# A change to a kernel

A Trainium2 kernel in raw Bass. Each change is traced through the code before it is run; then its result is given, and at the end why.

## The inputs

From the reference program:

~~~python
D_MODEL = 1024
BATCH = 1
SEQ = 256
DEPTH = 1
RMS_EPS = 1e-6
NEG_BIG = -1e30
TINY = 1e-20
HG_HEADS = 4
HG_DK = 128
HG_DV = 128
HG_CHUNK = 64
MOBA_HEADS = 4
MOBA_DH = 128
MOBA_BLOCK = 256
MOBA_TOPK = 3
MOBA_Q_CHUNK = 32
DSA_HEADS = 4
DSA_DH = 128
DSA_KV_RANK = 256
IDX_HEADS = 8
IDX_DIM = 64
DSA_TOPK_MAX = 256
DSA_Q_BLOCK = 128
REL_BUCKETS = 32
REL_MAX_DIST = 2048
N_BRANCH = 3
D_FF = ((8 * D_MODEL // 3 + 255) // 256) * 256
HG_W = HG_HEADS * HG_DV
MOBA_W = MOBA_HEADS * MOBA_DH
DSA_W = DSA_HEADS * DSA_DH
IN_SIZES = (HG_HEADS * HG_DK, HG_HEADS * HG_DK, HG_W, HG_W,
            MOBA_W, MOBA_W, MOBA_W,
            DSA_W, DSA_KV_RANK,
            IDX_HEADS * IDX_DIM, IDX_DIM, IDX_HEADS,
            N_BRANCH * D_MODEL)
IN_WIDTH = sum(IN_SIZES)
kernel_name = 'hybrid_hgrn2_moba_dsa_gated_block'
_drawn_inputs = setup_inputs
def setup_inputs(seed: int = 0) -> dict:
    key = jax.random.key(seed)
    ks = jax.random.split(key, 24)
    f32 = jnp.float32
    def nrm(k, shape, scale):
        return jax.random.normal(k, shape, f32) * scale
    def gain(k, shape):
        return 1.0 + 0.05 * jax.random.normal(k, shape, f32)
    return {
        'x': nrm(ks[0], (BATCH, SEQ, D_MODEL), 1.0),
        'w_in': nrm(ks[1], (DEPTH, D_MODEL, IN_WIDTH), D_MODEL ** -0.5),
        'pre_mix_norm': gain(ks[2], (DEPTH, D_MODEL)),
        'post_mix_norm': gain(ks[3], (DEPTH, D_MODEL)),
        'pre_ffn_norm': gain(ks[4], (DEPTH, D_MODEL)),
        'post_ffn_norm': gain(ks[5], (DEPTH, D_MODEL)),
        'hg_lb_logits': nrm(ks[6], (DEPTH, HG_HEADS * HG_DK), 0.5),
        'hg_norm_w': gain(ks[7], (DEPTH, HG_DV)),
        'dsa_kv_norm': gain(ks[8], (DEPTH, DSA_KV_RANK)),
        'dsa_w_uk': nrm(ks[9], (DEPTH, DSA_KV_RANK, DSA_HEADS, DSA_DH), DSA_KV_RANK ** -0.5),
        'dsa_w_uv': nrm(ks[10], (DEPTH, DSA_KV_RANK, DSA_HEADS, DSA_DH), DSA_KV_RANK ** -0.5),
        'idx_k_norm_w': gain(ks[11], (DEPTH, IDX_DIM)),
        'idx_k_norm_b': nrm(ks[12], (DEPTH, IDX_DIM), 0.02),
        'rel_bias': nrm(ks[13], (REL_BUCKETS, MOBA_HEADS + DSA_HEADS), 0.5),
        'w_branch_a': nrm(ks[14], (DEPTH, HG_W, D_MODEL), HG_W ** -0.5),
        'w_branch_b': nrm(ks[15], (DEPTH, MOBA_W, D_MODEL), MOBA_W ** -0.5),
        'w_branch_c': nrm(ks[16], (DEPTH, DSA_W, D_MODEL), DSA_W ** -0.5),
        'w_out': nrm(ks[17], (DEPTH, D_MODEL, D_MODEL), D_MODEL ** -0.5),
        'w_ffn_in': nrm(ks[18], (DEPTH, D_MODEL, 2 * D_FF), D_MODEL ** -0.5),
        'w_ffn_out': nrm(ks[19], (DEPTH, D_FF, D_MODEL), D_FF ** -0.5),
    }
def setup_inputs(seed=0):
    import zlib
    import numpy as np
    out = dict(_drawn_inputs(seed))
    spreads = {}
    factors = {'dsa_kv_norm': 2.813, 'hg_norm_w': 3.543}
    for name, (base, spread) in spreads.items():
        noise = np.random.default_rng([zlib.crc32(name.encode()), seed]).standard_normal(out[name].shape)
        drawn = base * np.exp(spread * noise) if base else spread * noise
        out[name] = __import__('jax').numpy.asarray(drawn.astype(out[name].dtype))
    for name, factor in factors.items():
        out[name] = (out[name] * factor).astype(out[name].dtype)
    return out
~~~

## The kernel

This version passes the check below. Parts that the changes do not touch are left out, as marked.

~~~python
from contextlib import ExitStack
import concourse.bass as bass
import numpy as np
from concourse import mybir
F32 = mybir.dt.float32
F32R = mybir.dt.float32r
U8 = mybir.dt.uint8
ALU = mybir.AluOpType
ACT = mybir.ActivationFunctionType
AX = mybir.AxisListType
P = 128
D = 1024
S = 256
TT = S // P
KT = D // P
H = 4
# ... lines 17 to 19 left out
RT = RK // P
# ... lines 21 to 27 left out
BUCKETS, TW, SKEW = 32, 384, 16
# ... lines 29 to 34 left out
def plan_blocks():
    blocks = [(n, KT, w) for n, _, w in IN_BLOCKS]
    for c in range(2):
        blocks += [(f"gate{b}{c}", KT, 512) for b in BRANCHES]
        blocks += [(f"branch{b}{c}", H, 512) for b in BRANCHES]
    blocks += [(f"out{c}", KT, 512) for c in range(2)]
    for j in range(DFF // 512):
        blocks += [(f"fg{j}", KT, 512), (f"fu{j}", KT, 512)]
    blocks += [("fgu", KT, 512)]
# ... lines 44 to 46 left out
BLOCKS = plan_blocks()
BLOCK = {n: b for b, (n, _, _) in enumerate(BLOCKS)}
def plan_units():
    units = []
    for b, (name, n, w) in enumerate(BLOCKS):
        if name == "out0":
            units += [(b + c, kt + k, w) for kt in (0, n // 2) for c in range(2) for k in range(0, n // 2, 2)]
        elif name != "out1":
            units += [(b, kt, w) for kt in range(0, n, 2)]
        if name == "dq":
            units += [(BLOCK["uk"], 0, HW), (BLOCK["uv"], 0, HW)]
    return units[:-2]
UNITS = plan_units()
OFFSETS = [int(v) for v in np.cumsum([0] + [P * 2 * w for _, _, w in UNITS])]
LAST_UNIT = {BLOCKS[b][0]: u for u, (b, _, _) in enumerate(UNITS)}
# ... lines 62 to 70 stand in the diff
                                          "mkT0", "mkT1", "ml0", "ml1", "ml2", "L64", "L128",
                                          "mP0", "mP1", "mP2", "ho0", "ho1", "mO0", "mO1", "yaT0", "yaT1",
                                          "mT0", "mT1", "mT2", "mT3", "h2T00", "h2T01", "h2T10", "h2T11"]
        + [f"fT{i}" for i in range(FT // 2)])
JOB = {n: m for m, n in enumerate(JOBS)}
INDEXER = [(0, (0, 2, 4, 6)), (0, (1, 3, 5, 7)), (1, (0, 2)), (1, (4, 6)), (1, (1, 3)), (1, (5, 7))]
def bias_runs():
    n = np.arange(S)
    half = BUCKETS // 2
    nf = np.maximum(n, half).astype(np.float32)
    large = half + (np.log(nf / half) / np.log(2048 / half) * (BUCKETS - half)).astype(np.int32)
    return np.where(n < half, n, np.minimum(large, BUCKETS - 1))
def constants():
    eye = np.eye(P, dtype=np.float32)
    i, j = np.arange(P)[None, :], np.arange(P)[:, None]
    levels = np.stack([((i // (2 * s)) == (j // (2 * s)))[:, np.arange(P) // s % 2 == 1] & ((j // s) % 2 == 0)
                       for s in LEVELS], 1).astype(np.float32)
    hot = np.zeros((BUCKETS + 1, TW), np.float32)
    bucket = bias_runs()
    for m in range(TW):
        dist = S - 1 - m
        hot[bucket[dist] if dist >= 0 else BUCKETS, m] = 1.0
# ... lines 93 to 99 stand in the diff
        def sb(name, shape, dt=F32, stack=ctx):
            return stack.enter_context(nc.sbuf_tensor(name, shape, dt))
        def sem(name):
            return ctx.enter_context(nc.semaphore(name))
        ring = ExitStack()
        raw = sb("raw", [P, RING, 1024], stack=ring)
        ring.close()
        wl = sb("wl", [P, RING, 1024], F32R)
        wh = sb("wh", [P, SPLIT, 1024], F32R)
        hTh = sb("hTh", [P, KT, S], F32R)
        hTl = sb("hTl", [P, KT, S], F32R)
        eye = sb("eye", [P, P])
        cols = sb("cols", [P, NCOLS])
        st = sb("st", [P, 160])
        post = sb("post", [P, D])
        tmp = sb("tmp", [P, 2, 512])
        sig = sb("sig", [P, 3, TT, 512])
        yh = [sb(f"yh{b}", [P, H, S], F32R) for b in range(3)]
        yl = [sb(f"yl{b}", [P, H, S], F32R) for b in range(3)]
        early = ExitStack()
        x0 = sb("x0", [P, TT, D], stack=early)
# ... lines 121 to 124 left out
        ckvT = sb("ckvT", [P, RT, S], stack=early)
        ikT = sb("ikT", [P, S], stack=early)
        ckvh, ckvl = yh[0][:, 0:RT], yl[0][:, 0:RT]
        hqT = sb("hqT", [P, H, S], stack=early)
        iqT = hqT
        kT = sb("kT", [P, H, S], stack=early)
        pre = sb("pre", [P, H, S], stack=early)
        suf = sb("suf", [P, H, S], stack=early)
        att = [sb(f"att{i}", [P, H, S], stack=early) for i in range(2)]
        tri = sb("tri", [P, H, TW], stack=early)
        qT = sb("qT", [P, H, S], stack=early)
        kcT = sb("kcT", [P, H, S], stack=early)
        vc = sb("vc", [P, TT, HW], stack=early)
        mv = sb("mv", [P, TT, HW], stack=early)
# ... lines 139 to 144 stand in the diff
        relu = tmp
        score = sb("score", [P, TW], stack=early)
        work = sb("work", [P, TW], stack=early)
        rel8 = score[0:2 * H]
        hot = work[0:BUCKETS + 1]
# ... lines 150 to 160 left out
        mTh = sb("mTh", [P, KT, S], F32R, stack=merging)
        mTl = sb("mTl", [P, KT, S], F32R, stack=merging)
# ... lines 163 to 165 left out
        merging.close()
        fT_h = sb("fTh", [P, FT, S], F32R, stack=late)
        fT_l = sb("fTl", [P, FT, S], F32R, stack=late)
        late.close()
        bank = [ctx.enter_context(nc.psum_tensor(f"bank{b}", [P, 512], F32)) for b in range(8)]
# ... lines 171 to 181 stand in the diff
        rel_row, rel_stored, bias_loaded = sem("rel_row"), sem("rel_stored"), sem("bias_loaded")
        act_step, dve_step, pool_step = sem("act_step"), sem("dve_step"), sem("pool_step")
        names = """
            ckv_high ckv_low ckv_ready down_mean down_rstd down_squares exp_done fT_high final_ready
            gates_ready h2_high h2_input h2_rstd hT_high hT_ready hg_sig ik_ready ik_rstd ik_squares
            lat_rstd lat_squares lb_delta level_built logits_max mT_high merged o_rstd o_squares
            o_sums one_exp out_mean out_rstd out_squares out_sums prob_ready relu_used score_ready
            silu_last stored x1_ready x1_squares x_rstd x_squares y_high
        """.split()
        s = {n: sem(n) for n in names}
        def block_bank(name, t):
            n = BLOCK[name]
            return 2 * (n % 2) + t, n // 2
# ... lines 195 to 197 left out
        def wait_block(eng, name, t):
            b, n = block_bank(name, t)
            eng.wait_ge(bank_full[b], n + 1)
            return bank[b]
        def wait_job(eng, name):
            b, n = job_bank(name)
            eng.wait_ge(bank_full[b], n + 1)
            return bank[b]
        def block_read(name, t):
            b, n = block_bank(name, t)
            return bank_read[b], n + 1
        def job_read(name):
            b, n = job_bank(name)
            return bank_read[b], n + 1
        def after_job(eng, name):
            eng.wait_ge(*job_read(name))
        def after_block(eng, name):
            eng.wait_ge(*block_read(name, TT - 1))
        def wait_unit_used(eng, u):
            b, kt, _ = UNITS[u]
            name, n_kt, _ = BLOCKS[b]
            if kt + 2 == n_kt:
                if name in ("uk", "uv"):
                    wait_job(eng, "kc1" if name == "uk" else "vc1")
                else:
                    wait_block(eng, name, TT - 1)
            else:
                eng.wait_ge(unit_used, NOT_LAST[u])
        X_SS, X_RS, LAT_SS, LAT_RS, IK_MEAN, IK_SS, IK_RS = 0, 2, 4, 6, 8, 10, 12
# ... lines 227 to 229 left out
        OUT_P, OUT_SS, OUT_RS, X1_SS, X1_RS = 92, 96, 98, 100, 102
        DN_P, DN_SS, DN_RS = 104, 108, 110
        HALF, RMS_TMP, ZERO = 112, 120, 130
        def col(name, i=0):
            a = COLS[name][0] + i
            return cols[:, a:a + 1]
        def stat(i, n=1):
            return st[:, i:i + n]
        tri3 = tri[:]
        prob3 = prob[:].rearrange("p (h k) -> p h k", h=H)
        probT3 = probT[:].rearrange("p (h k) -> p h k", h=H)
        lvl3 = lvl[:].rearrange("p (l k) -> p l k", l=len(LEVELS))
        def half_kt(ap, t, j):
# ... lines 243 to 266 stand in the diff
                    sp.dma_start(scratch.rearrange("(h p m) -> h p m", h=2 * H, p=SKEW), rows).then_inc(rel_stored, 16)
                if BIAS_LOAD <= u < BIAS_LOAD + P // SKEW:
                    if u == BIAS_LOAD:
                        sp.wait_ge(rel_stored, 16)
                    q = (u - BIAS_LOAD) * SKEW
                    skewed = bass.AP(scratch.tensor, P - 1 - q, [[TW - 1, SKEW], [SKEW * TW, 2 * H], [1, S]])
                    sp.dma_start(bias[q:q + SKEW], skewed).then_inc(bias_loaded, 16)
                if u == FIRST_UNIT["branch11"] - 1:
                    sp.wait_ge(s["merged"], 4)
                    sp.dma_start(x1[:], x_rows).then_inc(x1_loaded, 16)
                    sp.dma_start(wf, pre_ffn.to_broadcast([P, D])).then_inc(x1_loaded, 16)
                if u == LAST_UNIT["down0"]:
                    sp.wait_ge(s["x1_ready"], TT)
                    sp.dma_start(post[:], post_ffn.to_broadcast([P, D])).then_inc(post_loaded, 16)
            y_rows = out.rearrange("o (t p) d -> p (o t) d", p=P)
            for t in range(TT):
                for c in range(2):
                    sl = slice(c * 512, (c + 1) * 512)
                    sp.wait_ge(s["final_ready"], 2 * t + c + 1)
                    sp.dma_start(y_rows[:, t, sl], mo[:, t, sl]).then_inc(s["stored"], 16)
            sp.wait_ge(s["stored"], 16 * 2 * TT)
        @block.scalar
        def _(act):
            last = [None]
            n_steps = [0]
            next_unit = [0]
            def did(ins, semaphore=None, value=None):
                if semaphore is None:
                    n_steps[0] += 1
                    semaphore, value = act_step, n_steps[0]
                ins.then_inc(semaphore, 1)
                last[0] = (semaphore, value)
            def settle():
                act.wait_ge(*last[0])
            def high_until(u_end):
# ... lines 302 to 343 stand in the diff
            def stage_copy(name, slot, w, src_units):
                high_until(src_units)
                act.wait_ge(s["x_rstd"], 1)
                for t in range(TT):
                    ps = wait_block(act, name, t)
                    did(act.activation(stage[:, slot, t, 0:w], ps[:, 0:w], ACT.Copy, scale=stat(X_RS + t)), *block_read(name, t))
            stage_copy("lat", 0, 512, LAST_UNIT["lat"] + 4)
            for t in range(TT):
                settle()
                did(act.activation(relu[:, 0, 0:RK], stage[:, 0, t, 0:RK], ACT.Square, accum_out=stat(LAT_SS + t)), s["lat_squares"], t + 1)
            stage_copy("idx", 1, 328, LAST_UNIT["idx"] + 4)
            def copy_jobs(jobs, dst):
                for i, name in enumerate(jobs):
                    ps = wait_job(act, name)
                    did(act.activation(dst(i), ps[:, 0:512], ACT.Copy), *job_read(name))
            def flat(ap, i):
                return ap[:, 2 * i:2 * i + 2, :].rearrange("p h t -> p (h t)")
            high_until(12)
            after_job(act, "ckvT")
            did(act.activation(ckvh, ckvT[:], ACT.Copy), s["ckv_high"], 1)
            high_until(13)
            copy_jobs(["iqT0"], lambda i: flat(iqT, 0))
            high_until(15)
            copy_jobs(["iqT1"], lambda i: flat(iqT, 1))
            stage_copy("dq", 2, 512, 17)
            copy_jobs(["kc0", "kc1"], lambda i: flat(kcT, i))
            high_until(18)
            copy_jobs(["vc0", "vc1"], lambda i: vc[:, i, :])
            for i in range(6):
                high_until(19 + i // 2)
# ... lines 374 to 376 left out
                did(act.activation(relu[:, i % 2], ps[:, 0:512], ACT.Relu, scale=DI ** -0.5), *job_read(f"ix{i}"))
            stage_copy("hf", 0, 512, 21)
            high_until(22)
            copy_jobs(["dqT0", "dqT1"], lambda i: flat(qT, i))
            high_until(24)
            for i in range(2):
                ps = wait_job(act, f"hfT{i}")
                did(act.activation(flat(pre, i), ps[:, 0:512], ACT.Sigmoid))
                did(act.activation(flat(kT, i), ps[:, 0:512], ACT.Sigmoid, scale=-1.0), *job_read(f"hfT{i}"))
            wait_job(act, "ikT")
            stage_copy("hq", 1, 512, 25)
            high_until(27)
            copy_jobs(["hqT0", "hqT1"], lambda i: flat(hqT, i))
            high_until(29)
            def exps(k):
                act.wait_ge(s["logits_max"], k + 1)
                for t in range(TT):
                    for h in range(H):
                        i = 8 * k + t * H + h
                        row = prob3[:, h, 0:P] if t == 0 else prob3[:, h, P:TW]
                        ins = act.activation(row, row, ACT.Exp, bias=stat(NMAX + i), accum_out=stat(SUM + i))
# ... lines 398 to 480 left out
            for t in range(TT):
                settle()
                act.wait_ge(s["x1_ready"], TT)
                did(act.activation(mo[:, t, :], x1[:, t, :], ACT.Square, accum_out=stat(X1_SS + t)), s["x1_squares"], t + 1)
            def silu(name, j, w):
# ... lines 486 to 488 left out
                for t in range(TT):
                    ps = wait_block(act, name, t)
                    ins = act.activation(fg[:, j % 2, t, 0:w], ps[:, 0:w], ACT.Silu, scale=stat(X1_RS + t))
# ... lines 492 to 495 left out
            def f_high(j, n):
                for i in range(2 * j, 2 * j + n):
                    ps = wait_job(act, f"fT{i}")
                    did(act.activation(fT_h[:, 2 * i:2 * i + 2, :].rearrange("p k t -> p (k t)"), ps[:, 0:512], ACT.Copy),
                        s["fT_high"], i + 1)
            for j in range(5):
                if j:
                    high_until(LAST_UNIT[f"fu{j - 1}"] + 6)
                    f_high(j - 1, 2)
                high_until(LAST_UNIT[f"fg{j}"] + 4)
                silu(f"fg{j}", j, 512)
            high_until(LAST_UNIT["fu4"] + 6)
            f_high(4, 2)
            high_until(LAST_UNIT["fgu"] + 4)
            silu("fgu", 5, 256)
            high_until(LAST_UNIT["fgu"] + 7)
            f_high(5, 1)
            for c in range(2):
                high_until(LAST_UNIT[f"down{c}"] + 4)
                for t in range(TT):
                    ps = wait_block(act, f"down{c}", t)
                    settle()
                    did(act.activation(tmp[:, t], ps[:, 0:512], ACT.Square, scale=ROOT, accum_out=stat(DN_P + 2 * t + c)),
                        s["down_squares"], 2 * c + t + 1)
        @block.vector
        def _(dve):
            last = [None]
            n_steps = [0]
            next_unit = [0]
            def did(ins, semaphore=None, value=None):
                if semaphore is None:
                    n_steps[0] += 1
                    semaphore, value = dve_step, n_steps[0]
                ins.then_inc(semaphore, 1)
                last[0] = (semaphore, value)
            def settle():
                if last[0] is not None:
                    dve.wait_ge(*last[0])
            def low_until(u_end):
# ... lines 535 to 575 stand in the diff
            settle()
            did(dve.tensor_tensor(stat(OML, H), stat(OML, H), stat(ONE, H), ALU.mult))
            settle()
            did(dve.tensor_tensor(stat(LB, H), stat(OML, H), stat(OML, H), ALU.subtract))
            settle()
            did(dve.tensor_scalar(stat(OML, H), stat(LB, H), -1.0, 1.0, ALU.mult, ALU.add))
            low_until(6)
            ps = wait_job(dve, "rel")
            did(dve.tensor_copy(rel8, ps[0:2 * H, 0:TW]), *job_read("rel"))
            low_until(9)
            dve.wait_ge(s["lat_rstd"], 1)
            for t in range(TT):
                did(dve.tensor_scalar(stage[:, 0, t, 0:RK], stage[:, 0, t, 0:RK], stat(LAT_RS + t), None, ALU.mult),
                    s["ckv_ready"], t + 1)
            low_until(11)
            ps = wait_job(dve, "ckvT")
            a = COLS["kv_norm"][0]
            did(dve.tensor_tensor(ckvT[:], heads(ps[:], RT), cols[:, a:a + RT].rearrange("p (k o) -> p k o", o=1).to_broadcast([P, RT, S]), ALU.mult),
                *job_read("ckvT"))
            low_until(12)
            dve.wait_ge(s["ckv_high"], 1)
            did(dve.tensor_tensor(ckvl, ckvT[:], ckvh.bitcast(F32), ALU.subtract), s["ckv_low"], 1)
            after_block(dve, "idx")
            ik = stage[:, 1, :, 256:256 + DI]
            did(dve.tensor_reduce(stat(IK_MEAN, 2), ik, AX.X, ALU.add))
            settle()
            did(dve.tensor_scalar(stat(IK_MEAN, 2), stat(IK_MEAN, 2), -1.0 / DI, None, ALU.mult))
            settle()
            for t in range(TT):
                did(dve.tensor_scalar(ikc[:, t], stage[:, 1, t, 256:256 + DI], stat(IK_MEAN + t), None, ALU.add))
            did(dve.tensor_scalar(iws[:], stage[:, 1, :, 256 + DI:256 + DI + NI], NI ** -0.5, None, ALU.mult))
            settle()
            did(dve.tensor_tensor(ikn[:, :, 0:DI], ikc[:], ikc[:], ALU.mult))
            settle()
            did(dve.tensor_reduce(stat(IK_SS, 2), ikn[:, :, 0:DI], AX.X, ALU.add), s["ik_squares"], 1)
# ... lines 611 to 613 left out
            for t in range(TT):
                for c in range(2):
                    did(dve.tensor_scalar(ikn[:, t, c * DI:(c + 1) * DI], ikc[:, t], stat(IK_RS + t), None, ALU.mult),
                        s["ik_ready"], 2 * t + c + 1)
            low_until(16)
            ps = wait_job(dve, "ikT")
            did(dve.tensor_scalar(ikT[:], ps[:, 0:S], col("ik_w"), col("ik_b"), ALU.mult, ALU.add), *job_read("ikT"))
# ... lines 621 to 623 left out
            def add_heads(i):
                after_job(dve, f"ix{i}")
# ... lines 626 to 649 left out
            for r in range(NKEEP // 8):
                src = score if r == 0 else work
# ... lines 652 to 671 left out
            def logits(pre_, k, head0):
                for i in range(3):
                    ps = wait_job(dve, f"{pre_}l{i}")
                    if i == 0:
                        bs = bias[:, head0:head0 + H, P:S]
                        dst = prob3[:, :, 0:P]
                        src = heads(ps[:])
                    else:
# ... lines 680 to 682 left out
                        src = heads(ps[:], 2)
# ... lines 684 to 710 left out
            def level(i):
# ... lines 712 to 716 left out
                for t in range(TT):
                    upper = tri3[:, :, 2 * P * t:2 * P * t + P].rearrange("p h (g two k) -> p h g two k", two=2, k=w)[:, :, :, 1, :]
                    src = ps[:, t * S:(t + 1) * S].rearrange("p (h g k) -> p h g k", h=H, k=w)
# ... lines 720 to 821 left out
            def weigh(t, c):
                sl = slice(c * 512, (c + 1) * 512)
# ... lines 824 to 828 left out
            def second_input(t):
# ... lines 830 to 835 left out
                for c in range(2):
                    sl = slice(c * 512, (c + 1) * 512)
# ... lines 838 to 853 left out
            for t in range(TT):
                did(dve.tensor_tensor(mo[:, t, 512:D], wait_block(dve, "out1", t)[:], post[:, 512:D], ALU.mult), *block_read("out1", t))
# ... lines 856 to 860 left out
            def up(name, j, w, off):
# ... lines 862 to 867 left out
                for t in range(TT):
                    ps = wait_block(dve, name, t)
                    settle()
                    did(dve.scalar_tensor_tensor(out=fa[:, j % 2, t, 0:w], in0=ps[:, off:off + w], scalar=stat(X1_RS + t),
                                                 in1=fg[:, j % 2, t, 0:w], op0=ALU.mult, op1=ALU.mult), *block_read(name, t))
            def f_low(j, n):
                for i in range(2 * j, 2 * j + n):
                    ps = wait_job(dve, f"fT{i}")
                    dve.wait_ge(s["fT_high"], i + 1)
                    did(dve.tensor_tensor(fT_l[:, 2 * i:2 * i + 2, :].rearrange("p k t -> p (k t)"), ps[:, 0:512],
                                          fT_h[:, 2 * i:2 * i + 2, :].rearrange("p k t -> p (k t)").bitcast(F32), ALU.subtract),
                        *job_read(f"fT{i}"))
# ... lines 880 to 891 left out
            low_until(len(UNITS))
            dve.wait_ge(post_loaded, 32)
            for c in range(2):
                for t in range(TT):
                    sl = slice(c * 512, (c + 1) * 512)
                    ps = wait_block(dve, f"down{c}", t)
                    if c:
                        dve.wait_ge(s["down_squares"], TT + t + 1)
                        settle()
                        did(dve.scalar_tensor_tensor(out=stat(DN_SS + t), in0=stat(DN_P + 2 * t), scalar=EPS, in1=stat(DN_P + 2 * t + 1),
                                                     op0=ALU.add, op1=ALU.add), s["down_mean"], t + 1)
                    else:
                        dve.wait_ge(s["x1_squares"], TT)
                    did(dve.tensor_tensor(mo[:, t, sl], ps[:], post[:, sl], ALU.mult))
                    if c:
                        dve.wait_ge(s["down_rstd"], t + 1)
                        settle()
                        for k in range(2):
                            sk = slice(k * 512, (k + 1) * 512)
                            did(dve.scalar_tensor_tensor(out=mo[:, t, sk], in0=mo[:, t, sk], scalar=stat(DN_RS + t), in1=x1[:, t, sk],
                                                         op0=ALU.mult, op1=ALU.add), s["final_ready"], 2 * t + k + 1)
        @block.gpsimd
        def _(pool):
            last = [None]
            n_steps = [0]
            def did(ins, semaphore=None, value=None):
                if semaphore is None:
                    n_steps[0] += 1
                    semaphore, value = pool_step, n_steps[0]
                ins.then_inc(semaphore, 1)
                last[0] = (semaphore, value)
            def settle():
                pool.wait_ge(*last[0])
# ... lines 925 to 941 stand in the diff
            pool.wait_ge(s["ik_squares"], 1)
            rstd(IK_RS, IK_SS, 2, DI, s["ik_rstd"])
            for t in range(TT):
                pool.wait_ge(s["relu_used"], 2 if t == 0 else 6)
# ... lines 946 to 949 left out
            after_job(pool, "hqT1")
# ... lines 951 to 953 left out
            for i, w in enumerate(LEVELS + [P]):
                g = H * S // (2 * w)
                a_lo, a_up = halves(att[i % 2], w)
                k_lo, _ = halves(kT[:], w)
                _, q_up = halves(hqT[:], w)
                p_lo, p_up = halves(pre[:], w)
                s_lo, s_up = halves(suf[:], w)
                if i >= 2:
                    wait_job(pool, f"L{LEVELS[i - 2]}")
                did(pool.tensor_tensor(a_lo, k_lo, s_lo, ALU.mult))
                did(pool.tensor_tensor(a_up, q_up, p_up, ALU.mult), s["level_built"], i + 1)
                settle()
                if w < P:
                    did(pool.tensor_tensor(s_lo, s_lo, p_up[:, :, w - 1:w].to_broadcast([P, g, w]), ALU.mult))
                    settle()
                    did(pool.tensor_tensor(p_up, p_up, p_lo[:, :, w - 1:w].to_broadcast([P, g, w]), ALU.mult))
# ... lines 970 to 972 left out
            def root(dst, src, done, value):
                did(pool.tensor_tensor(stat(dst), stat(src), stat(HALF), ALU.pow), done, value)
# ... lines 975 to 983 left out
        def _(pe):
            next_unit = [0]
            next_job = [0]
            def begin(name):
                assert JOBS[next_job[0]] == name, (JOBS[next_job[0]], name)
# ... lines 989 to 992 left out
                return bank[b]
            def end(name, ins):
                ins.then_inc(bank_full[job_bank(name)[0]], 1)
            def lhs_of(name):
                if name.startswith("branch"):
                    b = int(name[6])
                    return yh[b], yl[b]
                if name.startswith("out"):
                    return mTh, mTl
                if name.startswith("down"):
# ... lines 1003 to 1016 stand in the diff
                bk, n = block_bank(name, t)
                if kt0 == 0 and n:
# ... lines 1019 to 1026 stand in the diff
                        ins = pe.matmul(bank[bk][:, 0:w], lhs[:, kt, t * P:(t + 1) * P], rhs[:, k], start=first, stop=final)
                if kt0 + 2 == n_kt:
                    ins.then_inc(bank_full[bk], 1)
                elif t == TT - 1:
                    ins.then_inc(unit_used, 1)
            def units(u_end):
                while next_unit[0] <= u_end:
                    for t in range(TT):
                        products(next_unit[0], t)
                    next_unit[0] += 1
            def units_by_tile(u_end):
                for t in range(TT):
                    for u in range(next_unit[0], u_end + 1):
                        products(u, t)
                next_unit[0] = u_end + 1
            def transposes(name, sources):
                ps = begin(name)
                for i, src in enumerate(sources):
                    ins = pe.transpose(ps[:, i * P:(i + 1) * P], src, eye[:])
# ... lines 1046 to 1077 stand in the diff
            units(10)
            after_block(pe, "idx")
            transposes("iqT1", tiles(stage[:, 1], 0))
            units(11)
            pe.wait_ge(s["ckv_low"], 1)
            u = next_unit[0]
            wait_weights(u)
            for i in range(2):
                ps = begin(f"kc{i}")
                for k in range(2):
                    h = 2 * i + k
                    for r in range(RT):
                        for w_, c_ in ((wh, ckvh), (wl, ckvh), (wh, ckvl)):
                            at = r * HW + h * P
                            ins = pe.matmul(ps[:, k * S:(k + 1) * S], w_[:, u % (SPLIT if w_ is wh else RING), at:at + P], c_[:, r, :],
                                            start=r == 0 and w_ is wh and c_ is ckvh, stop=r == RT - 1 and c_ is ckvl)
# ... lines 1094 to 1096 left out
            for t in range(TT):
                ps = begin(f"vc{t}")
                for r in range(RT):
                    for c_, w_ in ((ckvh, wh), (ckvh, wl), (ckvl, wh)):
                        ins = pe.matmul(ps[:], c_[:, r, t * P:(t + 1) * P], w_[:, u % (SPLIT if w_ is wh else RING), r * HW:(r + 1) * HW],
                                        start=r == 0 and w_ is wh and c_ is ckvh, stop=r == RT - 1 and c_ is ckvl)
                end(f"vc{t}", ins)
            next_unit[0] = u + 1
            pe.wait_ge(s["ik_ready"], 4)
            transposes("ikT", [ikn[:, t] for t in range(TT)])
            units(14)
            after_job(pe, "iqT1")
            after_job(pe, "ikT")
            for i in range(6):
# ... lines 1111 to 1115 left out
                for k, h in enumerate(its_heads):
                    b = DI * (h % 2)
                    ins = pe.matmul(ps[:, k * w:(k + 1) * w], iqT[b:b + DI, h // 2, t * P:(t + 1) * P], ikT[b:b + DI, 0:w], start=True, stop=True)
# ... lines 1119 to 1288 left out
            after_job(pe, "fT9")
# ... lines 1290 to 1293 left out
            after_job(pe, "fT10")
            units(LAST_UNIT["down1"] - SPLIT)
            units_by_tile(LAST_UNIT["down1"])
def weight_stream(w_in, w_uk, w_uv, w_branch, w_out, w_ffn_in, w_ffn_out):
    start = {n: c for n, c, _ in IN_BLOCKS}
    parts = []
    for b, kt, w in UNITS:
        name = BLOCKS[b][0]
        if name in start:
            pieces = [(w_in, start[name], w)]
        elif name.startswith("gate"):
            pieces = [(w_in, C_G + int(name[4]) * D + int(name[5]) * 512, 512)]
        elif name.startswith("branch"):
            pieces = [(w_branch[int(name[6])], int(name[7]) * 512, 512)]
        elif name.startswith("out"):
            pieces = [(w_out, int(name[3]) * 512, 512)]
        elif name in ("uk", "uv"):
            pieces = [(w_uk if name == "uk" else w_uv, 0, HW)]
        elif name == "fgu":
            pieces = [(w_ffn_in, 5 * 512, 256), (w_ffn_in, DFF + 5 * 512, 256)]
        elif name.startswith("fg"):
            pieces = [(w_ffn_in, int(name[2]) * 512, 512)]
        elif name.startswith("fu"):
# ... lines 1317 to 1319 left out
        rows = slice(kt * P, (kt + 2) * P)
        unit = np.concatenate([m[rows, c:c + n] for m, c, n in pieces], axis=1)
        parts.append(unit.reshape(2, P, w).transpose(1, 0, 2).reshape(-1))
    return np.concatenate(parts)
def kernel(x, w_in, pre_mix_norm, post_mix_norm, pre_ffn_norm, post_ffn_norm, hg_lb_logits, hg_norm_w, dsa_kv_norm,
# ... lines 1325 to 1328 left out
    w_in, w_out, w_ffn_in, w_ffn_out = (np.asarray(a)[0] for a in (w_in, w_out, w_ffn_in, w_ffn_out))
    w_branch = [np.asarray(a)[0] for a in (w_branch_a, w_branch_b, w_branch_c)]
    def by_partition(a):
        return np.asarray(a).reshape(-1, P).T
    def twice(a):
        return np.concatenate([np.asarray(a).reshape(DI, 1)] * 2)
    eye, levels, hot = constants()
# ... lines 1336 to 1341 stand in the diff
        "eye_in": eye, "levels_in": levels, "hot_in": hot,
        "rel_in": np.ascontiguousarray(np.concatenate([np.asarray(rel_bias)], axis=1)),
        "hg_norm": np.ascontiguousarray(hg_norm_w),
        "post_mix": np.ascontiguousarray(post_mix_norm),
        "pre_ffn": np.ascontiguousarray(pre_ffn_norm),
        "post_ffn": np.ascontiguousarray(post_ffn_norm),
# ... lines 1348 to 1350 left out
    out = nc.dram_tensor("out", (1, S, D), F32, kind="ExternalOutput").ap()
    build_block(nc, **args, out=out)
    r = run_bass_kernel_spmd(nc, [arrays], core_ids=[0])
    return r.results[0]["out"]
~~~

## The check

Each version is built for the chip and then run in the instruction-level simulator with its race detector on. The run must end, and the outputs must be finite and agree with the reference within bounds. A version can fail by a data race, a semaphore race, a deadlock, NaN or inf, wrong values, a read of memory that it has not written, or a refusal by the build. The simulator fills memory that was never written with NaN and refuses most reads of bytes that still belong to an earlier tile.

## Change 1, to the kernel above

~~~diff
--- before.py
+++ after.py
@@ -62,9 +62,10 @@
 FIRST_UNIT = {BLOCKS[b][0]: u for u, (b, _, _) in reversed(list(enumerate(UNITS)))}
 NOT_LAST = list(int(v) for v in np.cumsum([kt + 2 != BLOCKS[b][1] for b, kt, _ in UNITS]))
 RING, SPLIT = 10, 6
+EARLY = 2
 BIAS_STORE, BIAS_LOAD = 14, 18
 LEVELS = [1, 2, 4, 8, 16, 32, 64]
-JOBS = (["hT00", "hT01", "hT10", "hT11", "rel", "ckvT", "iqT0", "iqT1", "kc0", "kc1", "vc0", "vc1", "ikT"]
+JOBS = (["rel", "ckvT", "iqT0", "iqT1", "kc0", "kc1", "vc0", "vc1", "ikT"]
         + [f"ix{i}" for i in range(6)] + ["dqT0", "dqT1", "hfT0", "hfT1", "hqT0", "hqT1",
                                           "diag0", "diag1", "dl0", "dl1", "dl2", "L1", "L2", "L4", "dP0", "dP1", "dP2", "L8",
                                           "dO0", "dO1", "mqT0", "mqT1", "L16", "L32",
@@ -93,7 +94,7 @@
     return eye, np.ascontiguousarray(levels.reshape(P, -1)), hot
 COLS = {"pre_mix": (0, 8), "lb": (8, 12), "kv_norm": (12, 14), "ik_w": (14, 15), "ik_b": (15, 16)}
 NCOLS = 16
-def build_block(nc, w_stream, x_in, cols_in, eye_in, levels_in, hot_in, rel_in,
+def build_block(nc, w_stream, x_in, xT_in, cols_in, eye_in, levels_in, hot_in, rel_in,
                 hg_norm, post_mix, pre_ffn, post_ffn, out):
     ctx = ExitStack()
     with ctx:
@@ -139,6 +140,7 @@
         hv = x0[:, 0].rearrange("p (t n) -> p t n", t=TT)
         gw = x0[:, 1].rearrange("p (t n) -> p t n", t=TT)
         bias = sb("bias", [P, 2 * H, S], stack=early)
+        xT = bias
         prob = sb("prob", [P, H * TW], stack=early)
         probT = sb("probT", [P, H * TW], stack=early)
         rel = sb("rel", [BUCKETS + 1, 2 * H], stack=early)
@@ -171,11 +173,14 @@
         scratch = nc.dram_tensor("bias_scratch", [2 * H * SKEW * TW], F32, kind="Internal").ap()
         raw_loaded = [sem(f"raw_loaded{i}") for i in range(RING)]
         half_high, half_low = sem("half_high"), sem("half_low")
+        half_loaded = [[sem(f"half_loaded{u}{k}") for k in range(2)] for u in range(EARLY)]
+        warm_set = sem("warm_set")
+        xT_loaded = [sem(f"xT_loaded{j}") for j in range(3)]
         high_done, low_done, unit_used = sem("high_done"), sem("low_done"), sem("unit_used")
-        hT1_ready, half_set = sem("hT1_ready"), sem("half_set")
+        half_set = sem("half_set")
         bank_full = [sem(f"bank_full{b}") for b in range(8)]
         bank_read = [sem(f"bank_read{b}") for b in range(8)]
-        x_loaded = [[sem(f"x_loaded{t}{c}") for c in range(2)] for t in range(TT)]
+        x_loaded = [sem(f"x_loaded{t}") for t in range(TT)]
         eye_loaded, cols_loaded = sem("eye_loaded"), sem("cols_loaded")
         rel_loaded, post_loaded, hgn_loaded = sem("rel_loaded"), sem("post_loaded"), sem("hgn_loaded")
         x1_loaded, lvl_loaded = sem("x1_loaded"), sem("lvl_loaded")
@@ -243,24 +248,34 @@
             return ap[:, 4 * j:4 * j + 4, t * P:(t + 1) * P]
         def heads(ap, n=H):
             return ap.rearrange("p (h k) -> p h k", h=n)
-        def inp(t, j):
-            return tmp[:, j] if t == 0 else probT[:, 512 * j:512 * (j + 1)]
         block = ctx.enter_context(nc.Block())
         @block.sync
         def _(sp):
             x_rows = x_in.rearrange("o (t p) d -> p (o t) d", p=P)
-            def x_tile(t):
-                for c in range(2):
-                    sl = slice(c * 512, (c + 1) * 512)
-                    sp.dma_start(x0[:, t, sl], x_rows[:, t, sl]).then_inc(x_loaded[t][c], 16)
-            x_tile(0)
+            def early_unit(u):
+                w = UNITS[u][2]
+                src = w_stream[OFFSETS[u]:OFFSETS[u + 1]].rearrange("(p n) -> p n", p=P)
+                for k in range(2):
+                    sl = slice(k * w, (k + 1) * w)
+                    sp.dma_start(raw[:, u, sl], src[:, sl]).then_inc(half_loaded[u][k], 16)
+            sp.dma_start(xT[:, 0:2], xT_in[:, 0:2]).then_inc(xT_loaded[0], 16)
+            early_unit(0)
+            sp.dma_start(xT[:, 2:4], xT_in[:, 2:4]).then_inc(xT_loaded[1], 16)
+            early_unit(1)
+            sp.dma_start(xT[:, 4:KT], xT_in[:, 4:KT]).then_inc(xT_loaded[2], 16)
             for u, (b, kt, w) in enumerate(UNITS):
+                if u < EARLY:
+                    continue
                 if u >= RING:
                     wait_unit_used(sp, u - RING)
                 src = w_stream[OFFSETS[u]:OFFSETS[u + 1]].rearrange("(p n) -> p n", p=P)
                 sp.dma_start(raw[:, u % RING, 0:2 * w], src).then_inc(raw_loaded[u % RING], 16)
-                if u == 0:
-                    x_tile(1)
+                if u == 2:
+                    sp.dma_start(eye[:], eye_in).then_inc(eye_loaded, 16)
+                    sp.dma_start(hot, hot_in).then_inc(rel_loaded, 16)
+                    sp.dma_start(rel[0:BUCKETS, :], rel_in).then_inc(rel_loaded, 16)
+                if u in (3, 4):
+                    sp.dma_start(x0[:, u - 3], x_rows[:, u - 3]).then_inc(x_loaded[u - 3], 16)
                 if u == BIAS_STORE:
                     after_job(sp, "rel")
                     rows = rel8.rearrange("h (o m) -> h o m", o=1).to_broadcast([2 * H, SKEW, TW])
@@ -302,42 +317,41 @@
                 while next_unit[0] <= min(u_end, len(UNITS) - 1):
                     u = next_unit[0]
                     w = UNITS[u][2]
-                    act.wait_ge(raw_loaded[u % RING], 16 * (u // RING + 1))
+                    if u < EARLY:
+                        for k in range(2):
+                            sl = slice(k * w, (k + 1) * w)
+                            act.wait_ge(half_loaded[u][k], 16)
+                            did(act.activation(wh[:, u, sl], raw[:, u, sl], ACT.Copy), half_high, 2 * u + k + 1)
+                        next_unit[0] += 1
+                        continue
+                    act.wait_ge(raw_loaded[u % RING], 16 * (u // RING + (u % RING >= EARLY)))
                     if u >= SPLIT:
                         wait_unit_used(act, u - SPLIT)
-                    a = 0
-                    if u == 0:
-                        a = w
-                        did(act.activation(wh[:, 0, 0:a], raw[:, 0, 0:a], ACT.Copy), half_high, 1)
-                    did(act.activation(wh[:, u % SPLIT, a:2 * w], raw[:, u % RING, a:2 * w], ACT.Copy), high_done, u + 1)
+                    did(act.activation(wh[:, u % SPLIT, 0:2 * w], raw[:, u % RING, 0:2 * w], ACT.Copy), high_done, u + 1 - EARLY)
                     next_unit[0] += 1
-            act.dma_start(eye[:], eye_in).then_inc(eye_loaded, 16)
             act.dma_start(cols[:], cols_in).then_inc(cols_loaded, 16)
             act.wait_ge(half_set, 1)
             did(act.activation(stat(ZERO), stat(HALF), ACT.Exp))
-            act.dma_start(hot, hot_in).then_inc(rel_loaded, 16)
-            act.dma_start(rel[0:BUCKETS, :], rel_in).then_inc(rel_loaded, 16)
-            def input_high(n, t, j):
-                after_job(act, f"hT{t}{j}")
-                did(act.activation(half_kt(hTh, t, j), heads(inp(t, j)), ACT.Copy), s["hT_high"], n)
-            input_high(1, 0, 0)
+            def input_high(kt0, kt1):
+                act.wait_ge(cols_loaded, 16)
+                act.wait_ge(xT_loaded[min(kt0 // 2, 2)], 16)
+                for kt in range(kt0, kt1):
+                    did(act.activation(hTh[:, kt], xT[:, kt], ACT.Copy, scale=col("pre_mix", kt)), s["hT_high"], kt - 1)
+            high_until(0)
+            input_high(2, 4)
             high_until(1)
-            input_high(2, 1, 0)
-            input_high(3, 0, 1)
-            high_until(2)
-            input_high(4, 1, 1)
+            input_high(4, KT)
             high_until(3)
             act.dma_start(prob[:, 0:len(LEVELS) * P // 2], levels_in).then_inc(lvl_loaded, 16)
             act.dma_start(hgn[:], hg_norm.to_broadcast([P, P])).then_inc(hgn_loaded, 16)
             act.dma_start(post[:], post_mix.to_broadcast([P, D])).then_inc(post_loaded, 16)
-            act.wait_ge(s["hT_ready"], 2)
-            for t in range(TT):
-                for c in range(2):
-                    act.wait_ge(x_loaded[t][c], 16)
-                    if t or c:
-                        settle()
-                    did(act.activation(relu[:, c], x0[:, t, c * 512:(c + 1) * 512], ACT.Square,
-                                       accum_out=stat(OUT_P + 2 * t + c)), s["x_squares"], 2 * t + c + 1)
+            high_until(5)
+            for t in range(TT):
+                act.wait_ge(x_loaded[t], 16)
+                if t:
+                    settle()
+                did(act.activation(relu[:].rearrange("p c n -> p (c n)"), x0[:, t], ACT.Square,
+                                   accum_out=stat(X_SS + t)), s["x_squares"], t + 1)
             act.wait_ge(s["lb_delta"], 1)
             did(act.activation(stat(ONE, H), stat(ONE, H), ACT.Exp), s["one_exp"], 1)
             high_until(7)
@@ -535,41 +549,45 @@
                 while next_unit[0] <= min(u_end, len(UNITS) - 1):
                     u = next_unit[0]
                     w = UNITS[u][2]
-                    a = 0
-                    if u == 0:
-                        a = w
-                        dve.wait_ge(half_high, 1)
-                        did(dve.tensor_tensor(wl[:, 0, 0:a], raw[:, 0, 0:a], wh[:, 0, 0:a].bitcast(F32), ALU.subtract), half_low, 1)
-                    dve.wait_ge(high_done, u + 1)
-                    did(dve.tensor_tensor(wl[:, u % RING, a:2 * w], raw[:, u % RING, a:2 * w],
-                                          wh[:, u % SPLIT, a:2 * w].bitcast(F32), ALU.subtract), low_done, u + 1)
+                    assert u >= EARLY
+                    dve.wait_ge(high_done, u + 1 - EARLY)
+                    did(dve.tensor_tensor(wl[:, u % RING, 0:2 * w], raw[:, u % RING, 0:2 * w],
+                                          wh[:, u % SPLIT, 0:2 * w].bitcast(F32), ALU.subtract), low_done, u + 1 - EARLY)
                     next_unit[0] += 1
             def flat(ap, i):
                 return ap[:, 2 * i:2 * i + 2, :].rearrange("p h t -> p (h t)")
+            def early_low(u, k):
+                w = UNITS[u][2]
+                sl = slice(k * w, (k + 1) * w)
+                dve.wait_ge(half_high, 2 * u + k + 1)
+                did(dve.tensor_tensor(wl[:, u, sl], raw[:, u, sl], wh[:, u, sl].bitcast(F32), ALU.subtract), half_low, 2 * u + k + 1)
+            def input_low(kt):
+                if kt < 2:
+                    did(dve.tensor_scalar(hTh[:, kt], xT[:, kt], col("pre_mix", kt), None, ALU.mult))
+                    settle()
+                else:
+                    dve.wait_ge(s["hT_high"], kt - 1)
+                did(dve.scalar_tensor_tensor(out=hTl[:, kt], in0=xT[:, kt], scalar=col("pre_mix", kt), in1=hTh[:, kt].bitcast(F32),
+                                             op0=ALU.mult, op1=ALU.subtract), s["hT_ready"], kt + 1)
+            did(dve.memset(suf[:, 0], 1.0), warm_set, 1)
             dve.wait_ge(cols_loaded, 16)
+            dve.wait_ge(xT_loaded[0], 16)
+            input_low(0)
+            early_low(0, 0)
+            input_low(1)
+            early_low(0, 1)
+            for k in range(2):
+                input_low(2 + k)
+                early_low(1, k)
+            next_unit[0] = EARLY
+            input_low(4)
+            input_low(5)
+            low_until(2)
+            input_low(6)
+            input_low(7)
+            low_until(3)
             a, b_ = COLS["lb"]
             did(dve.tensor_tensor(stat(ONE, H), cols[:, a:b_], cols[:, a:b_], ALU.subtract), s["lb_delta"], 1)
-            def scale_input(t, j):
-                ps = wait_job(dve, f"hT{t}{j}")
-                w4 = cols[:, 4 * j:4 * j + 4].rearrange("p (k o) -> p k o", o=1).to_broadcast([P, 4, P])
-                did(dve.tensor_tensor(heads(inp(t, j)), heads(ps[:]), w4, ALU.mult), *job_read(f"hT{t}{j}"))
-            def low_input(j):
-                dve.wait_ge(s["hT_high"], 2 * j + 1)
-                did(dve.tensor_tensor(half_kt(hTl, 0, j), heads(inp(0, j)), half_kt(hTh, 0, j).bitcast(F32), ALU.subtract),
-                    s["hT_ready"], j + 1)
-            scale_input(0, 0)
-            low_input(0)
-            low_until(0)
-            scale_input(1, 0)
-            low_until(1)
-            scale_input(0, 1)
-            scale_input(1, 1)
-            low_until(2)
-            low_input(1)
-            low_until(4)
-            dve.wait_ge(s["x_squares"], 4)
-            parts = stat(OUT_P, 4).rearrange("p (t c) -> p t c", c=2)
-            did(dve.tensor_tensor(stat(X_SS, 2), parts[:, :, 0], parts[:, :, 1], ALU.add), s["out_sums"], 1)
             low_until(5)
             dve.wait_ge(s["one_exp"], 1)
             did(dve.reciprocal(stat(OML, H), stat(ONE, H)))
@@ -925,17 +943,12 @@
             did(pool.memset(rel[BUCKETS:BUCKETS + 1, :], NEG), rel_row, 1)
             settle()
             did(pool.memset(stat(HALF, 8), -0.5), half_set, 1)
-            for j in range(2):
-                pool.wait_ge(s["hT_high"], 2 * j + 2)
-                did(pool.tensor_tensor(half_kt(hTl, 1, j), heads(inp(1, j)), half_kt(hTh, 1, j).bitcast(F32), ALU.subtract),
-                    hT1_ready, j + 1)
-            did(pool.memset(suf[:], 1.0))
             def rstd(dst, src, n, count, done, value=1):
                 settle()
                 did(pool.tensor_scalar(stat(RMS_TMP, n), stat(src, n), 1.0 / count, EPS, ALU.mult, ALU.add))
                 settle()
                 did(pool.tensor_tensor(stat(dst, n), stat(RMS_TMP, n), stat(HALF, n), ALU.pow), done, value)
-            pool.wait_ge(s["out_sums"], 1)
+            pool.wait_ge(s["x_squares"], TT)
             rstd(X_RS, X_SS, 2, D, s["x_rstd"])
             pool.wait_ge(s["lat_squares"], 2)
             rstd(LAT_RS, LAT_SS, 2, RK, s["lat_rstd"])
@@ -1003,14 +1016,12 @@
                     return fT_h, fT_l
                 return hTh, hTl
             def wait_weights(u):
-                pe.wait_ge(low_done, u + 1)
+                pe.wait_ge(low_done, u + 1 - EARLY)
             def products(u, t):
                 b, kt0, w = UNITS[u]
                 name, n_kt, _ = BLOCKS[b]
                 high, low = lhs_of(name)
-                if (u, t) == (0, 0):
-                    pe.wait_ge(half_low, 1)
-                elif t == 0:
+                if t == 0:
                     wait_weights(u)
                 rh = wh[:, u % SPLIT, 0:2 * w].rearrange("p (k n) -> p k n", k=2)
                 rl = wl[:, u % RING, 0:2 * w].rearrange("p (k n) -> p k n", k=2)
@@ -1019,8 +1030,6 @@
                     pe.wait_ge(bank_read[bk], n)
                 for k in range(2):
                     kt = kt0 + k
-                    if (u, t, k) == (0, 0, 1):
-                        wait_weights(0)
                     for lhs, rhs in ((high, rh), (high, rl), (low, rh)):
                         first = kt == 0 and lhs is high and rhs is rh
                         final = kt == n_kt - 1 and lhs is low
@@ -1046,32 +1055,38 @@
                 end(name, ins)
             def tiles(src, h0=None):
                 return [src[:, t, (h0 + k) * P:(h0 + k + 1) * P] for k in range(2) for t in range(TT)]
-            def input_transposes(t, j):
-                pe.wait_ge(x_loaded[t][j], 16)
-                transposes(f"hT{t}{j}", [x0[:, t, (4 * j + k) * P:(4 * j + k + 1) * P] for k in range(4)])
-            pe.wait_ge(eye_loaded, 16)
-            input_transposes(0, 0)
-            input_transposes(0, 1)
-            input_transposes(1, 0)
-            input_transposes(1, 1)
-            pe.wait_ge(s["hT_ready"], 1)
-            products(0, 0)
-            products(1, 0)
-            pe.wait_ge(hT1_ready, 1)
-            products(0, 1)
-            products(1, 1)
-            next_unit[0] = 2
-            pe.wait_ge(s["hT_ready"], 2)
-            products(2, 0)
-            pe.wait_ge(hT1_ready, 2)
-            products(2, 1)
-            next_unit[0] = 3
+            def early_products(u):
+                b, kt0, w = UNITS[u]
+                banks = [bank[block_bank(BLOCKS[b][0], t)[0]] for t in range(TT)]
+                for k in range(2):
+                    kt = kt0 + k
+                    high, low = (a[:, u, k * w:(k + 1) * w] for a in (wh, wl))
+                    pe.wait_ge(s["hT_ready"], kt + 1)
+                    pe.wait_ge(half_high, 2 * u + k + 1)
+                    for t in range(TT):
+                        sl = slice(t * P, (t + 1) * P)
+                        pe.matmul(banks[t][:, 0:w], hTh[:, kt, sl], high, start=kt == 0, stop=False)
+                        pe.matmul(banks[t][:, 0:w], hTl[:, kt, sl], high, start=False, stop=False)
+                    pe.wait_ge(half_low, 2 * u + k + 1)
+                    for t in range(TT):
+                        ins = pe.matmul(banks[t][:, 0:w], hTh[:, kt, t * P:(t + 1) * P], low, start=False, stop=False)
+                ins.then_inc(unit_used, 1)
+            pe.wait_ge(warm_set, 1)
+            for _ in range(10):
+                pe.matmul(bank[3][:, 0:P], suf[:, 0, 0:P], suf[:, 0, P:S], start=True, stop=True)
+            for u in range(EARLY):
+                early_products(u)
+            next_unit[0] = EARLY
+            pe.wait_ge(s["hT_ready"], 6)
+            units(2)
+            pe.wait_ge(s["hT_ready"], KT)
             units(4)
             pe.wait_ge(rel_loaded, 32)
             pe.wait_ge(rel_row, 1)
             ps = begin("rel")
             end("rel", pe.matmul(ps[0:2 * H, 0:TW], rel[:], hot, start=True, stop=True))
             units(9)
+            pe.wait_ge(eye_loaded, 16)
             pe.wait_ge(s["ckv_ready"], 2)
             transposes("ckvT", [stage[:, 0, t, k * P:(k + 1) * P] for k in range(RT) for t in range(TT)])
             transposes("iqT0", tiles(stage[:, 0], 2))
@@ -1336,6 +1351,7 @@
     arrays = {
         "w_stream": weight_stream(w_in, np.asarray(dsa_w_uk).reshape(RK, HW), np.asarray(dsa_w_uv).reshape(RK, HW), w_branch, w_out, w_ffn_in, w_ffn_out),
         "x_in": np.ascontiguousarray(x),
+        "xT_in": np.ascontiguousarray(np.asarray(x)[0].T.reshape(KT, P, S).transpose(1, 0, 2)),
         "cols_in": np.ascontiguousarray(np.concatenate(
             [by_partition(pre_mix_norm), by_partition(hg_lb_logits), by_partition(dsa_kv_norm),
              twice(idx_k_norm_w), twice(idx_k_norm_b)], axis=1)),
~~~

### Trace

1. The diff, hunk by hunk.
- Constants: `EARLY = 2` is new, and four `hT..` names leave `JOBS`.
- Signature: `xT_in` is added. `xT = bias`, an alias of shape [128, 8, 256].
- Semaphores: `half_loaded` (4), `warm_set` and `xT_loaded` (3) are added. `hT1_ready` goes. `x_loaded` drops from 4 to 2.
- SP: loads of `xT` in three pieces, units 0 and 1 in halves, then `eye`, `hot`, `rel` and `x0` between later units.
- ACT: half copies into `wh`, an offset on `high_done`, a new `raw_loaded` count, a new `input_high`, and squares straight into `X_SS`.
- DVE: offset `low_done`, `early_low`, `input_low`, and `memset(suf[:, 0], 1.0)`. The input scaling and the `out_sums` addition go.
- Pool: the low input halves and `did(pool.memset(suf[:], 1.0))` go, and the wait becomes `x_squares >= TT`.
- PE: input transposes are replaced by ten warm matmuls and `early_products`.
- Host: `xT_in` is built.

2. Layout of `xT_in`. `x[0].T` is (1024, 256), reshaped to (8, 128, 256) and transposed to (128, 8, 256). Element [p, kt, s] is x[s, kt*128+p], which matches `hTh[:, kt]` scaled by `col("pre_mix", kt)`. The alias fits because 2*H = 8 = KT.

3. Does the later bias load overwrite `xT` too soon? The first bias DMA is at u = 18, after `wait_unit_used(sp, 8)`. PE reaches unit 8 only after `pe.wait_ge(s["hT_ready"], KT)`, and `hT_ready` 8 follows every DVE read of `xT`. Each DVE read for kt >= 2 waited on ACT's `hT_high`. The alias is ordered.

4. `raw_loaded` counts. Units 0 and 1 use other semaphores, so slot 0 first counts at u = 10: 16*(1+0) = 16. For u = 2 it is 16*(0+1) = 16, and for u = 12 it is 16*(1+1) = 32. Slot 1 at u = 11 gives 16. These match the DMAs issued.

5. `high_done` and `low_done`. Unit 2 gives 1 and unit 3 gives 2. PE waits `u + 1 - EARLY`, so 1 for unit 2. The final unit follows the same offset on all three engines.

6. Early weights. ACT raises `half_high` to 1, 2 (unit 0) and 3, 4 (unit 1). DVE waits 1, 2, 3, 4 in the order (0,0), (0,1), (1,0), (1,1), and raises `half_low` likewise. `raw` and `wl` share bytes because `ring.close()` comes before `wl`; the subtraction is in place, same shape and same offsets, after ACT's copy finished. PE reads `wl` after `half_low`.

7. Can the start deadlock? ACT order is unit 0, kt 2-3, unit 1, kt 4-7, units 2-3, none of which waits on DVE. DVE wants `hT_high` 1, 2, then 3 to 6; `input_high` supplies `kt - 1`, so 1 to 6. SP does not block before u = 10, which needs `unit_used >= 1`, raised by `early_products(0)`. There is no cycle here.

8. `early_products`. Unit 0 k = 0 has `start=kt == 0` only on the first matmul of each of banks 0 and 1; the rest use `start=False`. Unit 2 has kt0 = 4, so `first` is false in `products`. Unit 3 closes with `bank_full`. `unit_used` becomes 1 and 2, as `NOT_LAST` states. Accumulation is intact.

9. Warm matmuls. They write `bank[3][:, 0:P]`, the bank of block 1's second tile. That block's first use starts with `start=True` on the same engine. The operands are `suf[:, 0, 0:P]` and `suf[:, 0, P:S]`, both covered by the DVE memset behind `warm_set`.

10. Jobs. Removing four names shifts job numbers by 4. The body of `job_bank` is left out, but waits are derived from it by name on every engine.

11. Moved loads. `pe.wait_ge(eye_loaded, 16)` now precedes `ckvT`, the first transpose. `rel_loaded` still reaches 32 from two DMAs. `x_loaded[t]` is waited on once per t, matching one DMA each.

12. The removed `pool.memset(suf[:], 1.0)`: who sets `suf` now? Its shape is [128, 4, 256]. The new line is `did(dve.memset(suf[:, 0], 1.0), warm_set, 1)`, which covers index 0, 256 of 1024 columns. The Pool level loop takes `s_lo, s_up = halves(suf[:], w)` over the whole tensor. At i = 0, w = 1, g = 4*256/2 = 512, and `did(pool.tensor_tensor(a_lo, k_lo, s_lo, ALU.mult))` reads 512 columns of each partition, spread over all four heads. Of these 128 lie in head 0, while 384 lie in heads 1 to 3.

13. Does another printed line write heads 1 to 3 first? ACT writes `pre`, `kT`, `hqT`, `qT`, `kcT` and `vc`; no printed line on any engine writes `suf` apart from this memset before the loop. The updates of `s_lo` inside the loop come after the read and multiply in place. `suf` has its own space in `early`, with no earlier alias on printed lines. Left-out Pool lines 946-949 and 951-953 are unchanged, and the earlier kernel relied on the removed full memset for this start value. So 768 columns have no writer, and the simulator holds NaN there. The read is certain on every schedule.

14. Remaining places. `OUT_P` and `out_sums` lose their early use; whether a left-out later line counts on `out_sums` cannot be seen, and such a line would act after the level loop if it concerns the output norm. Semaphores grow by five, and the printed arrays stay below the 256 on the core, of which some are reserved. No SBUF tensor is added. `relu[:].rearrange("p c n -> p (c n)")` is contiguous, and `settle()` separates its two writes.

15. Weighing. The ordering changes all close. The certain fault is the narrowed memset: Pool's first level multiply will read `suf[:, 1:4]` bytes that nothing has written. That read comes before any NaN product can reach the level matmuls and the output, so a read of unwritten memory is forecast ahead of NaN as a later symptom.

Verdict before the run: it reads memory that it has not written, or goes out of bounds (chance of passing: 4 in 100).

### Result

The version read memory that it had not written, or went out of bounds.

~~~text
RuntimeError: Attempt to read data for sbuf tensor suf (id: 33) accessed memory that's partially uninitialized
~~~

## Trying a fix

Steps 12 and 13 found it: the message names `suf`, "partially uninitialized", and only `suf[:, 0]`, 256 of 1024 columns, is set. The removed `pool.memset(suf[:], 1.0)` set the fault off. Pool must set `suf[:, 1:H]` to 1.0; DVE's short memset stays for the warm matmuls.

~~~diff
--- before.py
+++ after.py
@@ -944,4 +944,5 @@
             settle()
             did(pool.memset(stat(HALF, 8), -0.5), half_set, 1)
+            did(pool.memset(suf[:, 1:H], 1.0))
             def rstd(dst, src, n, count, done, value=1):
                 settle()
~~~

The two memsets now cover all four heads. The `settle()` in `rstd` orders Pool's own part before the level loop, and `warm_set` reaches Pool through PE, ACT and `after_job(pool, "hqT1")`. `pool_step` values come from the running counter, and no space is added. The remaining risk is a fault that the first one hid, most likely a left-out wait that still counts the removed `out_sums` increment. Chance of passing: 86 in 100.

The patched version passed the check.

The run confirms that `suf` was the only fault the check could meet; the forecast's doubt about a left-out wait on `out_sums` did not show. The patched version was not run on a chip. The patch cures the fault: heads 1 to 3 get their start value of 1.0, on the engine that reads them. It keeps the short Vector memset and the early products, and gives up only the saving of Pool's memset for those three heads.

## Why change 1 failed

The rule comes from the check: bytes must be written before an instruction like this `tensor_tensor` reads them. Before the change, Pool's own full memset, which the `settle()` opening the next `rstd` waited for, seeded every column ahead of the level loop.

A chip run (not run) would be harmed too: by the code, whatever lay in heads 1 to 3 would be multiplied into `att` and carried upward.

The trace in hindsight. Steps 12 and 13 decided it, and their counts recompute correctly.

The body of `halves` is left out; step 12 took the 512 columns from `g`, and `to_broadcast([P, g, w])` in the loop supports that shape. Step 10 took `job_bank` on trust; its definition is left out as well.

Step 14 left open whether an unseen line counts on `out_sums`. The patched version keeps that removal unchanged and passed, so in the simulator the doubt is settled.

To carry over. When a full-tensor memset is replaced by one over a slice for a new early reader, check every later reader of that tensor against the slice. Columns that the old memset seeded need a writer of their own before the first read.
